# A change to a kernel

A Trainium2 kernel in raw Bass. Each change is traced through the code before it is run; then its result is given, and at the end why.

## The inputs

From the reference program:

~~~python
D_MODEL = 2048
BATCH = 1
SEQ = 512
DEPTH = 1
DEC_BATCH = 8
DEC_SEQ = 1
PAST_LEN = 4096
PAGE_SIZE = 128
D_HG = D_MODEL // 2
D_NSA = D_MODEL - D_HG
HG_DK = 128
HG_DV = 128
HG_HEADS = D_HG // HG_DK
HG_CHUNK = 32
NSA_DH = 64
NSA_HEADS = D_NSA // NSA_DH
NSA_KV_HEADS = 4
NSA_GROUP = NSA_HEADS // NSA_KV_HEADS
KV_DIM = NSA_KV_HEADS * NSA_DH
CMP_L = 32
CMP_D = 16
CMP_R = CMP_L // CMP_D
CMP_HID = 2 * NSA_DH
SLC_L = 64
N_SEL = 16
WINDOW = 512
SLC_QBLK = 16
WIN_QBLK = 128
D_IN = 4 * D_HG + 2 * D_NSA + 6 * KV_DIM + 3 * NSA_HEADS
ALPHA = (2.0 * DEPTH) ** 0.25
BETA = (8.0 * DEPTH) ** -0.25
LN_EPS = 1e-5
RMS_EPS = 1e-6
FORCED_SCORE = 1e4
kernel_name = 'hymba_hgrn2_nsa_decode_step'
_drawn_inputs = setup_inputs
def setup_inputs(seed: int = 0) -> dict:
    key = jax.random.key(seed)
    ks = jax.random.split(key, 16)
    nrm = jax.random.normal
    f32 = jnp.float32
    n_pages = PAST_LEN // PAGE_SIZE
    n_pool = (DEC_BATCH * n_pages * 5) // 4
    win_buf = min(WINDOW, PAST_LEN)
    x_prompt = nrm(ks[0], (BATCH, SEQ, D_MODEL), f32)
    x_sample = nrm(ks[1], (DEC_BATCH, DEC_SEQ, D_MODEL), f32)
    cache_kv = nrm(ks[2], (DEPTH, n_pool, PAGE_SIZE, 4, NSA_KV_HEADS, NSA_DH), f32)
    cache_win = nrm(ks[3], (DEPTH, DEC_BATCH, win_buf, 2, NSA_KV_HEADS, NSA_DH), f32)
    state_hgrn = 0.5 * nrm(ks[4], (DEPTH, DEC_BATCH, HG_HEADS, HG_DK, HG_DV), f32)
    page_table = jax.random.permutation(ks[5], n_pool)[:DEC_BATCH * n_pages].reshape(DEC_BATCH, n_pages).astype(jnp.int32)
    w_in = nrm(ks[6], (DEPTH, D_MODEL, D_IN), f32) * D_MODEL ** -0.5
    hg_lb = nrm(ks[7], (DEPTH + 1, D_HG), f32)
    hg_norm_g = 1.0 + 0.02 * nrm(ks[8], (DEPTH, D_HG), f32)
    cmp_w1 = nrm(ks[9], (DEPTH, 2, CMP_L, NSA_DH, CMP_HID), f32) * (CMP_L * NSA_DH) ** -0.5
    cmp_w2 = nrm(ks[10], (DEPTH, 2, CMP_HID, NSA_DH), f32) * CMP_HID ** -0.5
    cmp_pe = 0.5 * nrm(ks[11], (DEPTH, 2, CMP_L, NSA_DH), f32)
    w_out = nrm(ks[12], (DEPTH, D_MODEL, D_MODEL), f32) * (BETA * D_MODEL ** -0.5)
    ln_g = 1.0 + 0.02 * nrm(ks[13], (DEPTH, D_MODEL), f32)
    ln_b = 0.02 * nrm(ks[14], (DEPTH, D_MODEL), f32)
    return {'x_prompt': x_prompt, 'x_sample': x_sample, 'cache_kv': cache_kv, 'cache_win': cache_win,
            'state_hgrn': state_hgrn, 'page_table': page_table, 'w_in': w_in, 'hg_lb': hg_lb,
            'hg_norm_g': hg_norm_g, 'cmp_w1': cmp_w1, 'cmp_w2': cmp_w2, 'cmp_pe': cmp_pe,
            'w_out': w_out, 'ln_g': ln_g, 'ln_b': ln_b}
def setup_inputs(seed=0):
    import zlib
    import numpy as np
    out = dict(_drawn_inputs(seed))
    spreads = {}
    factors = {'cache_kv': 7.487, 'hg_norm_g': 8.0, 'ln_g': 2.755, 'ln_b': 2.788}
    for name, (base, spread) in spreads.items():
        noise = np.random.default_rng([zlib.crc32(name.encode()), seed]).standard_normal(out[name].shape)
        drawn = base * np.exp(spread * noise) if base else spread * noise
        out[name] = jnp.asarray(drawn.astype(out[name].dtype))
    for name, factor in factors.items():
        out[name] = (out[name] * factor).astype(out[name].dtype)
    return out
~~~

## The kernel

This version passes the check below. Parts that the changes do not touch are left out, as marked.

~~~python
from contextlib import ExitStack
import numpy as np
import concourse.bass as bass
from concourse import mybir
F32 = mybir.dt.float32
I32 = mybir.dt.int32
U32 = mybir.dt.uint32
ALU = mybir.AluOpType
ACT = mybir.ActivationFunctionType
AX_X = mybir.AxisListType.X
P = 128
D = 2048
KT = D // P
SEQ = 512
NB = 8
T = SEQ + NB
TH = T // 2
NQT = SEQ // P
HG = 8
KVH, G, DH = 4, 4, 64
CL, CD = 32, 16
# ... lines 22 to 26 left out
PSUB = SEQ // CD
PCMP = PSUB - 1
# ... lines 29 to 32 left out
SCALE = DH ** -0.5
# ... lines 34 to 49 left out
C_EPS = C_OWN + 256
# ... lines 51 to 66 left out
        for kind in range(2):
# ... lines 68 to 94 left out
    def sem(name):
        made.append(nc.alloc_semaphore(prefix + name))
        return made[-1]
# ... lines 98 to 105 left out
    def after(self, eng, s, n):
        eng.wait_ge(s, n + any(s is x for x in self.sems))
def hgrn_phase(nc, io, keep):
# ... lines 109 to 111 left out
    with ExitStack() as ctx:
        sb = lambda name, shape, dt=F32: ctx.enter_context(nc.sbuf_tensor(name, shape, dt))
        ps = lambda name, shape: ctx.enter_context(nc.psum_tensor(name, shape, F32))
        sem = _semaphores(nc, ctx)
        xT, w = keep["xT"], keep["w"]
        raw = [sb(n, [P, T]) for n in ("hfT", "hiT", "hqT", "hgT")]
        hf, hi, hq, hg = raw
        lbin = sb("lbin", [P, 2, HG])
        lbx = sb("lbx", [P, 5, HG])
        normg = sb("normg", [P, HG])
        hp = sb("hp", [P, 4])
        en, ep = sb("en", [P, T]), sb("ep", [P, T])
        fT, kT = sb("fT", [P, T]), sb("kT", [P, T])
# ... lines 125 to 132 left out
        kvn = sb("kvn", [NB, 2, P])
        Vbd = sb("Vbd", [NB, NB, P])
        osb, sq, rs, gg = sb("osb", [P, T]), sb("sq", [P, T]), sb("rs", [P, T]), sb("gg", [P, T])
        pj = [ps(f"pj{n}", [P, 2, 512]) for n in range(2)]
# ... lines 137 to 143 stand in the diff
        hp_ready = sem("hp_ready")
        exps, fk, fk1, lf, scan = sem("exps"), sem("fk"), sem("fk1"), sem("lf"), sem("scan")
        dlev, elev, xlev = sem("dlev"), sem("elev"), sem("xlev")
        dlast, elast, kd_r, qa_r = sem("dlast"), sem("elast"), sem("kd_r"), sem("qa_r")
# ... lines 148 to 156 left out
        after = leads.after
        block = ctx.enter_context(nc.Block())
        @block.gpsimd
        def _(pool):
# ... lines 161 to 169 stand in the diff
            sp.dma_start(const[:], io["const"]).then_inc(par_in, 16)
            sp.dma_start(masks[:], io["masks"]).then_inc(par_in, 16)
            sp.dma_start(keep["pgp"][:], io["pages"].rearrange("o (c g) -> (o c) g", g=NPAGE // 2)).then_inc(pgp_in, 16)
            def load(h, js):
                for j in js:
                    after(sp, proj, 4 * h + j - 1)
                    sp.dma_start(w[j % 2], io["w_in"][bass.ds(4 * h + j, 1)]
                                 .rearrange("a p k e -> p (a k) e")).then_inc(w_in[j % 2], 16)
            def load_kept(s):
                after(sp, proj, 4 * HG + s - 1)
                sp.dma_start(w[s % 2], io["w_in"][4 * HG + KV0 + s]).then_inc(w_in[s % 2], 16)
# ... lines 181 to 195 left out
            with sp.Fori(0, HG - 2) as i:
# ... lines 197 to 199 left out
            load(HG - 1, (2, 3))
            states(HG - 2, False)
            for s in range(4):
                load_kept(s)
            states(HG - 1, True)
            for s in range(4, 6):
                load_kept(s)
            for j in range(2):
                after(sp, w_in[j], 32 * HG + 48)
            after(sp, pgp_in, 16)
            after(sp, st_out, 16 * HG)
            after(sp, new_out, 16 * HG)
        @block.tensor
# ... lines 213 to 225 stand in the diff
                if end == KT:
                    mm.then_inc(proj, 1)
            def turn_values(h):
# ... lines 229 to 235 left out
                nc.tensor.transpose(pO[0:NB, 0:P], kT[:, SEQ:T], ident)
                nc.tensor.transpose(pO[0:NB, P:2 * P], hi[:, SEQ:T], ident).then_inc(s_t, 1)
# ... lines 238 to 254 left out
            def levels(h, c):
                if c == 0:
                    after(pe, xlev, 7 * h + 7)
                    after(pe, snew, h + 1)
                    after(pe, evac, 4 * h + 3)
                else:
                    after(pe, mk, 4 * h + c)
                cols = slice(c * P, (c + 1) * P)
                for n in range(NLEV):
                    left, right = (X[n], X[n]) if n < 7 else (kT, hq)
                    mm = nc.tensor.matmul(lev[:, n, :], left[:, cols], right[:, cols], start=True, stop=True)
                mm.then_inc(lv, 1)
# ... lines 267 to 282 left out
            def mean_squares(h):
                after(pe, sqs, h + 1)
                after(pe, mk, 4 * h + 4)
                nc.tensor.matmul(lev[:, 0:4, :], ones, sq[:, 0:SEQ], start=True, stop=True)
                nc.tensor.matmul(lev[:, 4, 0:NB], ones, sq[:, SEQ:T], start=True, stop=True).then_inc(ms, 1)
# ... lines 288 to 290 left out
            with pe.Fori(0, HG - 1) as i:
                project(i + 1, 0, 0, KT)
                turn_values(i)
                project(i + 1, 1, 0, 8)
                turn_decayed(i)
                project(i + 1, 1, 8, KT)
                state_terms(i)
                levels(i, 0)
                project(i + 1, 2, 0, 8)
                levels(i, 1)
                project(i + 1, 2, 8, 12)
                levels(i, 2)
                project(i + 1, 2, 12, KT)
                levels(i, 3)
                project(i + 1, 3, 0, 8)
                outputs(i)
                project(i + 1, 3, 8, KT)
                mean_squares(i)
            h = HG - 1
            project(HG, 0, 0, KT)
            turn_values(h)
            project(HG, 1, 0, 8)
            turn_decayed(h)
# ... lines 314 to 329 stand in the diff
                after(act, proj, 4 * h + j + 1)
                if free:
                    after(act, *free)
                nc.scalar.activation(raw[j][:].rearrange("p (a t) -> p a t", a=2), pj[j % 2][:, :, 0:TH],
                                     ACT.Copy).then_inc(evac, 1)
            def keep_strip(j):
                after(act, proj, 4 * HG + j + 1)
                nc.scalar.activation(keep["old"][:, j].rearrange("p (a t) -> p a t", a=2), pj[j % 2][:, :, 0:TH],
                                     ACT.Copy).then_inc(evac, 1)
            def first(h):
                after(act, evac, 4 * h + 1)
                after(act, fk, h)
                nc.scalar.activation(en[:], hf[:], ACT.Sigmoid)
                nc.scalar.activation(ep[:], hf[:], ACT.Sigmoid, scale=-1.0).then_inc(exps, 1)
                after(act, evac, 4 * h + 4)
                after(act, fin, h)
                nc.scalar.activation(gg[:], hg[:], ACT.Sigmoid).then_inc(eg, 1)
# ... lines 347 to 360 left out
            def norm(h):
                after(act, ms, h + 1)
                nc.scalar.activation(rs[:, 0:SEQ].rearrange("p (a b) -> p a b", a=4), lev[:, 0:4, :], ACT.Ln,
                                     scale=1.0 / P, bias=const[:, C_EPS:C_EPS + 1]).then_inc(lnm, 1)
                nc.scalar.activation(rs[:, SEQ:T], lev[:, 4, 0:NB], ACT.Ln,
                                     scale=1.0 / P, bias=const[:, C_EPS:C_EPS + 1]).then_inc(lnm, 1)
                after(act, lnm, 2 * h + 2)
                nc.scalar.activation(rs[:], rs[:], ACT.Exp, scale=-0.5).then_inc(rs_r, 1)
# ... lines 369 to 391 left out
        def _(v):
# ... lines 393 to 441 left out
            def decode_states(h):
# ... lines 443 to 450 left out
                nc.vector.tensor_tensor(Snew[:], Sold[:], spread(fT[:, SEQ:T], NB, P), ALU.mult).then_inc(sf, 1)
# ... lines 452 to 470 left out
            def finish(h):
# ... lines 472 to 475 left out
                nc.vector.tensor_copy(osb[:, SEQ:T], pM[:, 0, 0:NB]).then_inc(o_e, 1)
# ... lines 477 to 494 left out
    def __init__(self, eng, sem, i, n, plain=None):
        self.eng, self.sem, self.start, self.n, self.k, self.plain = eng, sem, i * n, n, 0, plain
# ... lines 497 to 507 left out
def middle_phase(nc, io, keep):
    const, oT, gS, qS, ngS = (keep[n] for n in ("const", "oT", "gS", "qS", "ngS"))
    xT, w = keep["xT"], keep["w"]
    w1, w2p, w2v, hb = keep["w1"], keep["w2p"], keep["w2v"], keep["hb"]
# ... lines 512 to 517 stand in the diff
        if i + 1 < STEPS:
            order.append(4 * HG + i + 1)
        order.append(4 * HG + NG0 + i)
    q_strip = lambda i: NKV + 1 if i == 0 else HEAD + 2 * (i - 1)
    ng_strip = lambda i: HEAD + 2 * i + (i + 1 < STEPS)
    share = {}
    for i in range(STEPS):
        if i + 1 < STEPS:
# ... lines 526 to 529 left out
        for u, (s, n) in enumerate(parts):
            a = done.get(s, 0)
            share[i * NU + u] = (s, a, a + n)
            done[s] = a + n
    with ExitStack() as ctx:
        sb = lambda name, shape, dt=F32: ctx.enter_context(nc.sbuf_tensor(name, shape, dt))
        ps = lambda name, shape: ctx.enter_context(nc.psum_tensor(name, shape, F32))
        sem = _semaphores(nc, ctx, "m_")
        old = keep["old"]
        Kr = sb("Kr", [P, 4, T])
# ... lines 540 to 542 left out
        q = [sb(f"mq{n}", [P, T]) for n in range(2)]
        ng = [sb(f"mng{n}", [P, T]) for n in range(2)]
        th = sb("th", [P, T])
        gN = sb("gN", [P, NQT, P])
        kcT, vc = sb("kcT_p", [P, 2, PCMP]), sb("vc_p", [32, KVH * DH])
        cs, cneg = sb("cs", [P, 2, NQT, 32]), sb("cneg", [P, NQT, 32])
        cmx, cden, crd = sb("cmx", [P, 2 * NQT]), sb("cden", [P, 2 * NQT]), sb("crd", [P, 2, NQT])
        pe_in = sb("pe_in", [P, 2, CL // 2])
        mx, nm = [sb(f"mx{n}", [P, 2]) for n in range(2)], [sb(f"nm{n}", [P, 2]) for n in range(2)]
        den, rd = [sb(f"den{n}", [P, 2]) for n in range(2)], [sb(f"rd{n}", [P, 2]) for n in range(4)]
        flat = old[:].rearrange("p s t -> p (s t)")
# ... lines 554 to 572 stand in the diff
        pagw, pagf = th[0:2 * NB, 0:P].rearrange("p (g s) -> p g s", g=NPAGE // 2), th[:, P:P + 2 * NB]
        row, X1 = keep["row"], keep["X1"]
        block = ctx.enter_context(nc.Block())
        def home(s):
            if s < NKV:
                kind, hp = divmod(s, 2)
                return (Kr[:, (kind - 2) + hp, :] if kind in (2, 4) else
                        old[:, {0: 0, 1: 2, 3: 4, 5: 6}[kind] + hp, :])
            if s == NKV:
                return bgT
            for i in range(STEPS):
# ... lines 584 to 587 left out
        def bank(s):
            return pS[0] if s < HEAD and s % 2 else pj
        def before(s):
            return s - 2 if s <= HEAD else s - 1
        def unit(U):
            i, u = divmod(U, NU)
            hp, g = divmod(i, G)
            br, qt = (None, None) if u == 0 else divmod(u - 1, NQT)
# ... lines 596 to 599 left out
        def _(sp):
            sp.dma_start(pe_in[:], io["pe"]).then_inc(par_in, 16)
            sp.dma_start(w1[:], io["w1"]).then_inc(par_in, 16)
            sp.dma_start(w2v[:], io["w2"]).then_inc(par_in, 16)
            def load(s):
                need(sp, proj, s - 1)
                sp.dma_start(w[s % 2], io["w_in"][order[s]]).then_inc(w_in[s % 2], 16)
# ... lines 607 to 623 left out
        def _(pe):
            def project(s, a, b):
                if a == 0:
                    need(pe, w_in[s % 2], 16 * (s // 2 - 2))
                    need(pe, evac, before(s) + 1)
                for k in range(a, b):
                    for n in range(2):
                        mm = nc.tensor.matmul(bank(s)[:, n, 0:TH], w[s % 2][:, k, :], xT[:, k, n * TH:(n + 1) * TH],
                                              start=(k == 0), stop=(k == KT - 1))
                if b == KT:
                    mm.then_inc(proj, 1)
                elif s == len(order) - 1:
                    mm.then_inc(x_read, 1)
            def page_rows():
                pe.wait_ge(pag_w, 1)
                nc.tensor.transpose(pS[1][:, 1, 400:400 + 2 * NB], pagw.rearrange("p g s -> p (g s)"),
                                    ident[0:2 * NB, 0:2 * NB]).then_inc(pag_t, 1)
            def turn(s):
                pe.wait_ge(evac, s + 1)
                need(pe, copied, s - 1)
                src, out = home(s), (pT, pO)[s % 2]
                for c in range(NQT):
                    mm = nc.tensor.transpose(out[:, c * P:(c + 1) * P], src[:, c * P:(c + 1) * P], ident)
                if s < NKV:
# ... lines 648 to 666 stand in the diff
                                          start=(n == 0), stop=(n == CL // 2 - 1))
                mm.then_inc(hid, 1)
            def compressed():
                pe.wait_ge(hs_r, 2)
                pe.wait_ge(w2s, 2)
                out = pS[1][:, 1]
                for hp in range(2):
                    for par in range(2):
                        nc.tensor.matmul(out[:, hp * 32:hp * 32 + PCMP], w2p[:, par, :], hs[:, 0, 2 * hp + par, :],
                                         start=(par == 0), stop=(par == 1))
                for h in range(KVH):
                    mm = nc.tensor.matmul(out[0:PCMP, 64 + h * DH:64 + (h + 1) * DH], hs[:, 1, h, :], w2v[:, 1, :],
                                          start=True, stop=True)
                mm.then_inc(kct, 1)
            def scores(U):
                i, hp, g, br, qt = unit(U)
# ... lines 683 to 689 left out
                for qr in range(NQT) if br is None else (qt,):
                    for par in range(2):
                        rows = slice(par * DH, (par + 1) * DH)
                        if br is None:
                            out, keys = pS[U % 2][:, par, 32 * qr:32 * qr + PCMP], kcT[rows, hp, :]
                        else:
                            n = (qt + 1) * P
                            out, keys = pS[U % 2][:, par, 0:n], Kr[rows, 2 * br + hp, 0:n]
                        mm = nc.tensor.matmul(out, q[i % 2][rows, qr * P:(qr + 1) * P], keys, start=True, stop=True)
# ... lines 699 to 705 stand in the diff
                if par == 0:
                    need(pe, pe_v, U)
                else:
                    pe.wait_ge(pe_a, U + 1)
                if br is None:
                    for qr in range(NQT):
                        mm = nc.tensor.transpose(pT[0:PCMP, qr * P:(qr + 1) * P], cs[:, par, qr, 0:PCMP], ident)
                else:
                    for c in range(qt + 1):
                        mm = nc.tensor.transpose(pT[:, c * P:(c + 1) * P], Pb[U % 3][:, par, c * P:(c + 1) * P], ident)
                mm.then_inc(pt, 1)
            def values(U):
                i, hp, g, br, qt = unit(U)
                pe.wait_ge(pe_a, U + 1)
                pe.wait_ge(pe_v, U + 1)
                if br is None:
                    need(pe, fin, i)
                    for par in range(2):
                        h = 2 * hp + par
                        mm = nc.tensor.matmul(pO[par * DH:(par + 1) * DH, :], vc[0:PCMP, h * DH:(h + 1) * DH],
                                              PTc[0:PCMP, par, :], start=True, stop=False)
# ... lines 727 to 735 left out
            for s in range(4, HEAD):
                project(s, 0, KT // 2)
                if s == 4:
                    page_rows()
# ... lines 740 to 747 stand in the diff
                    compressed()
                project(s, KT // 2, KT)
            for t in range(SLOTS):
                if t < STEPS * NU:
# ... lines 752 to 754 left out
                if mid > a:
                    project(s, a, mid)
                if 0 <= t - LAG_T < STEPS * NU:
                    turn_weights(t - LAG_T, 0)
                if b > mid:
                    project(s, mid, b)
                if 0 <= t - LAG_T < STEPS * NU:
                    turn_weights(t - LAG_T, 1)
                U = t - LAG_V
                if 0 <= U < STEPS * NU and U % NU in (0, NQT, 2 * NQT):
                    values(U)
        @block.scalar
        def _(act):
            def empty(s):
                act.wait_ge(proj, s + 1)
                for i in range(2, STEPS):
                    if s == q_strip(i):
                        act.wait_ge(s_p, NU * (i - 1))
# ... lines 773 to 776 left out
            def gates():
                act.wait_ge(turned, NKV + 1)
                nc.scalar.activation(gN[:].rearrange("p c n -> p (c n)"), pT[:], ACT.Sigmoid).then_inc(bg_s, 1)
                act.wait_ge(evac, NKV + 1)
                for n in range(3):
# ... lines 782 to 790 stand in the diff
                act.wait_ge(nm_r, U + 1)
                if br is None:
                    nc.scalar.activation(cs[:], cs[:], ACT.Exp, scale=SCALE).then_inc(p_e, 1)
                    return
                need(act, pt, 2 * (U - 2))
                n = (qt + 1) * P
                for par in range(2):
                    ins = nc.scalar.activation(Pb[U % 3][:, par, 0:n], pS[U % 2][:, par, 0:n], ACT.Exp,
                                               bias=nm[U % 2][:, par:par + 1], scale=SCALE,
                                               accum_out=den[U % 2][:, par:par + 1])
                ins.then_inc(p_e, 1)
            def empty_weights(U):
                i, hp, g, br, qt = unit(U)
                act.wait_ge(pt, 2 * U + 1)
                need(act, pv, 3 * (i - 1) + (0 if br is None else br + 1) + 1)
                if br is None:
                    nc.scalar.activation(PTc[0:PCMP, 0, :], pT[0:PCMP, :], ACT.Copy).then_inc(pe_a, 1)
                else:
                    nc.scalar.activation(blocks(br, 0, qt), pT[:, 0:(qt + 1) * P].rearrange("p (c n) -> p c n", n=P),
                                         ACT.Copy).then_inc(pe_a, 1)
            def bend(i):
                act.wait_ge(evac, ng_strip(i) + 1)
                need(act, ng_r, i)
                nc.scalar.activation(th[:], ng[i % 2][:], ACT.Tanh, scale=0.5).then_inc(th_r, 1)
            act.sem_inc(evac, 4)
            for s in range(4, HEAD):
                if s == 10:
                    act.wait_ge(bias_r, 1)
# ... lines 819 to 821 left out
            for t in range(SLOTS):
                if 0 <= t - LAG_T < STEPS * NU:
                    empty_weights(t - LAG_T)
                if t < STEPS * NU:
                    exps(t)
                s, a, b = share.get(t, (0, 0, 0))
                if b == KT:
                    empty(s)
                    for i in range(STEPS):
# ... lines 831 to 833 left out
        def _(pool):
            for n in range(2 * KVH):
                par = n % 2
                pool.wait_ge(evac, n // 2 + 1)
                rows = (home(n // 2)[par * DH:(par + 1) * DH, 0:SEQ].rearrange("p (n j a) -> p a j n", j=CD // 2, a=2))
# ... lines 839 to 844 stand in the diff
            for par in range(2):
                nc.gpsimd.tensor_copy(w2p[:, par, par * DH:(par + 1) * DH], w2v[:, 0, :]).then_inc(w2s, 1)
            def scale(U):
                i, hp, g, br, qt = unit(U)
                pool.wait_ge(rd_r, U + 1)
                for par in range(2):
                    if br is None:
                        nc.gpsimd.tensor_tensor(cs[:, par], cs[:, par],
                                                crd[:, par, :].unsqueeze(2).to_broadcast([P, NQT, 32]),
                                                ALU.mult).then_inc(sc_r, 1)
                    else:
                        p = Pb[U % 3][:, par, 0:(qt + 1) * P]
                        nc.gpsimd.tensor_scalar(p, p, rd[U % 4][:, par:par + 1], None, ALU.mult).then_inc(sc_r, 1)
            pairs = io["cache"].rearrange("g r (s d) -> (g r s) d", d=2 * KVH * DH)
            def page(r):
                if r < CD - 1:
                    pool.wait_ge(x_read, r + 1)
                else:
                    pool.wait_ge(proj, len(order))
                pool.indirect_dma_start(
                    out=X1[:, r, :], out_offset=None, in_=pairs,
# ... lines 866 to 872 stand in the diff
                        page(r)
        @block.vector
        def _(v):
# ... lines 876 to 879 left out
            def copy_rows(s):
                v.wait_ge(turned, s + 1)
                src = (pT, pO)[s % 2]
                V.tensor_copy(NV[:, :, s * P:(s + 1) * P], src[:].rearrange("p (c n) -> p c n", c=NQT)).then_inc(copied, 1)
# ... lines 884 to 894 stand in the diff
                out = pS[1][:, 1]
                V.tensor_copy(kcT[:], out[:, 0:64].rearrange("p (a n) -> p a n", a=2)[:, :, 0:PCMP]).then_inc(kc_r, 1)
                V.tensor_copy(vc[0:PCMP, :], out[0:PCMP, 64:320]).then_inc(kc_r, 1)
            def top(U):
                i, hp, g, br, qt = unit(U)
                b = U % 2
                v.wait_ge(s_p, U + 1)
                if br is None:
                    need(v, pt, 2 * (U - NU + 1))
                    s3 = cs[:].rearrange("p a q n -> p (a q) n")[:, :, 0:PCMP]
                    for par in range(2):
                        ins = V.tensor_tensor(cs[:, par, :, 0:PCMP],
                                              pS[b][:, par, 0:P].rearrange("p (q n) -> p q n", q=NQT)[:, :, 0:PCMP],
                                              cneg[:, :, 0:PCMP], ALU.add)
# ... lines 909 to 912 left out
                    V.tensor_tensor(s3, s3, cmx[:].unsqueeze(2).to_broadcast([P, 2 * NQT, PCMP]),
# ... lines 914 to 920 left out
                V.tensor_reduce(mx[b][:], pS[b][:, :, 0:n], AX_X, ALU.max).then_inc(m_x, 1)
                v.wait_ge(m_x, U + 1)
                V.tensor_scalar(nm[b][:], mx[b][:], -SCALE, None, ALU.mult).then_inc(nm_r, 1)
            def weigh(U):
                i, hp, g, br, qt = unit(U)
                gate = gN[:].rearrange("p q (n r g) -> p n g r q", n=4, r=8)
                v.wait_ge(p_e, U + 1)
                if br is None:
                    for par in range(2):
                        ins = V.tensor_tensor(cs[:, par], cs[:, par], cm, ALU.mult)
                    ins.then_inc(c_w, 1)
                    v.wait_ge(c_w, 3 * i + 1)
                    V.tensor_reduce(cden[:], cs[:].rearrange("p a q n -> p (a q) n")[:, :, 0:PCMP], AX_X,
                                    ALU.add).then_inc(c_w, 1)
                    v.wait_ge(c_w, 3 * i + 2)
                    V.tensor_scalar(cden[:], cden[:], 1.0, None, ALU.max).then_inc(c_w, 1)
                    v.wait_ge(c_w, 3 * i + 3)
                    V.reciprocal(crd[:].rearrange("p a q -> p (a q)"), cden[:]).then_inc(rd_a, 1)
                    v.wait_ge(rd_a, U + 1)
                    V.tensor_tensor(crd[:], crd[:], gate[:, 0, g, 2 * hp:2 * hp + 2, :], ALU.mult).then_inc(rd_r, 1)
                    return
                r = rd[U % 4]
# ... lines 943 to 948 stand in the diff
                need(v, pv, 3 * (i - 1) + (0 if br is None else br + 1) + 1)
                if br is None:
                    V.tensor_copy(PTc[0:PCMP, 1, :], pT[0:PCMP, :]).then_inc(pe_v, 1)
                else:
                    V.tensor_copy(blocks(br, 1, qt), pT[:, 0:(qt + 1) * P].rearrange("p (c n) -> p c n", n=P)
# ... lines 954 to 957 left out
            def finish(i):
                v.wait_ge(pv, 3 * i + 3)
                v.wait_ge(ng_r, i + 1)
                V.tensor_scalar(ngS[:, i, :], ng[i % 2][:, SEQ:T], 0.5, None, ALU.mult)
                V.scalar_tensor_tensor(oT[:, HG + i, 0:SEQ], pO[:], 0.5, ng[i % 2][:, 0:SEQ], ALU.mult,
                                       ALU.mult).then_inc(fin, 1)
            def query_rows(i):
                v.wait_ge(evac, q_strip(i) + 1)
                V.tensor_copy(qS[:, i, :], q[i % 2][:, SEQ:T])
            V.tensor_copy(pagw, keep["pgp"][:].unsqueeze(2).to_broadcast(
                [2 * NB, NPAGE // 2, P // (NPAGE // 2)])).then_inc(pag_w, 1)
            for s in range(NKV):
                copy_rows(s)
                if s == 2:
                    v.wait_ge(pag_t, 1)
                    V.tensor_scalar(pagf, pS[1][:, 1, 400:400 + 2 * NB], 2.0 * PAGE, const[:, C_SUB:C_SUB + 1],
                                    ALU.mult, ALU.add).then_inc(pag_f, 1)
                    v.wait_ge(pag_f, 1)
                    V.scalar_tensor_tensor(row[:], const[:, C_SLOT:C_SLOT + CD].unsqueeze(1).to_broadcast(
                        [P, 2 * NB, CD]), 2.0, pagf.unsqueeze(2).to_broadcast([P, 2 * NB, CD]), ALU.mult,
# ... lines 978 to 986 stand in the diff
                    compressed()
            v.wait_ge(cn, 2)
            v.wait_ge(bg_s, 1)
            for t in range(SLOTS):
                if 0 <= t - 1 < STEPS * NU:
                    weigh(t - 1)
                if t < STEPS * NU:
                    top(t)
                    if t % NU == 0:
                        query_rows(t // NU)
                if 0 <= t - LAG_T < STEPS * NU:
                    empty_weights(t - LAG_T)
                i, u = divmod(t, NU)
# ... lines 1000 to 1003 left out
def decode_output_phase(nc, io, keep):
    const, oT, gS, qS, ngS = (keep[n] for n in ("const", "oT", "gS", "qS", "ngS"))
    w1, w2p, w2v, hb = (keep[n] for n in ("w1", "w2p", "w2v", "hb"))
# ... lines 1007 to 1009 left out
    HSUB, HP = NSUB // 2, NPAGE // 2
# ... lines 1011 to 1016 left out
    with ExitStack() as ctx:
        sb = lambda name, shape, dt=F32: ctx.enter_context(nc.sbuf_tensor(name, shape, dt))
        ps = lambda name, shape: ctx.enter_context(nc.psum_tensor(name, shape, F32))
        sem = _semaphores(nc, ctx, "d_")
        X = [sb("Xr0", [P, CD, 2 * KVH * DH]), keep["X1"]]
        XT = [sb(f"XT{n}", [P, CD // 2, KVH, HSUB + 1]) for n in range(2)]
        hs2 = sb("hs2", [P, 2, KVH, HSUB])
        hs = [hs2[:, n] for n in range(2)]
# ... lines 1025 to 1049 left out
        pS = ps("dpS", [P, 1024])
# ... lines 1051 to 1057 left out
        flat = hs2[:].rearrange("p a h n -> p (a h n)")
# ... lines 1059 to 1061 left out
        x_in = [[sem("x_in0a"), sem("x_in0b")], keep["x_in1"]]
        edge = [sem("edge0"), sem("edge1")]
        w_in, w_out, new_in = sem("w_in"), sem("w_out"), sem("new_in")
        g_in, v_r, kn_r = sem("g_in"), sem("v_r"), sem("kn_r")
        tr, ev = [sem("tr0"), sem("tr1")], [sem("ev0"), sem("ev1")]
        hid, sgm, hs_r = ([sem(f"{n}{b}") for b in range(2)] for n in ("hid", "sgm", "hs"))
# ... lines 1068 to 1071 left out
        imp_r, imp, sc_r, rhs_r, ix, gi_r = (sem(n) for n in ("imp_r", "imp", "sc_r", "rhs_r", "ix", "gi_r"))
# ... lines 1073 to 1076 left out
        mm_r, yp_r, yq_r, ys_r, add_r, adds_r = (sem(n) for n in ("mm", "yp", "yq", "ys", "add", "adds"))
# ... lines 1078 to 1138 left out
        def _(sp):
            sp.dma_start(pages, io["pages"].to_broadcast([KVH, NB * NPAGE])).then_inc(pages_in, 16)
            def window(b):
# ... lines 1142 to 1145 left out
                sp.dma_start(Wt[0:112], win(0, 112)).then_inc(w_in, 16)
                sp.dma_start(Wt[112:127], win(112, 15)).then_inc(w_in, 16)
                sp.dma_start(Wt[127:128, 0:3], io["win"][b:b + 1, 509:512]).then_inc(w_in, 16)
                sp.dma_start(Wt[127:128, 3], new(1024, 512)).then_inc(w_in, 16)
                sp.dma_start(Vg[SL:SL + 1, NT - 1].rearrange("p h d -> p (h d)"), new(768, 256)).then_inc(new_in, 16)
                sp.wait_ge(w_in, 64 * b + 64)
# ... lines 1152 to 1167 left out
            for n in range(2):
                sp.wait_ge(hid[n], 2 * NB)
            for t in range(NQT):
                sp.dma_start(z[t], io["x"][t * P:(t + 1) * P]).then_inc(z_in, 16)
            sp.dma_start(gb, io["ln"].unsqueeze(0).to_broadcast([P, 2, D])).then_inc(gb_in, 16)
# ... lines 1173 to 1177 left out
            sp.dma_start(z[NQT][0:NB], io["x"][SEQ:T]).then_inc(z_in, 16)
# ... lines 1179 to 1191 left out
        def _(pool):
            pairs = cache.rearrange("g r (s d) -> (g r s) d", d=2 * KVH * DH)
            heads = cache.rearrange("g r (s d) -> (g r s) d", d=DH)
            for n in range(2):
                nc.gpsimd.memset(XT[n][:, :, :, HSUB:HSUB + 1], 0.0).then_inc(init, 1)
# ... lines 1197 to 1200 left out
            def rows(b, half, part):
# ... lines 1202 to 1205 left out
                for r in range(8 * part, 8 * part + 8):
# ... lines 1207 to 1209 left out
                    ).then_inc(x_in[half][part], 16)
# ... lines 1211 to 1235 left out
        def _(pe):
# ... lines 1237 to 1240 left out
            def turn(g, b, u):
                k, half = g % 2, half_of(g)
                a, hp, jg = u % 2, u // 2 % 2, u // 4
                if u % 4 == 0:
                    pe.wait_ge(x_in[half][jg], 128 * b + 128)
# ... lines 1246 to 1251 left out
            def product(p, g, n):
# ... lines 1253 to 1268 left out
                if n == NS - 1:
                    mm.then_inc(hid[g % 2], 1)
# ... lines 1271 to 1327 left out
            def values(b):
                pe.wait_ge(ptc_e, b + 1)
                pe.wait_ge(sc_r, b + 1)
# ... lines 1331 to 1359 left out
            def chosen_scores(b):
# ... lines 1361 to 1365 left out
                scores_of(b, pS, KgT, NSLC - 512, 512).then_inc(ss, 1)
            def newest(b, hp):
                if hp == 0:
                    pe.wait_ge(w_in, 64 * b + 64)
# ... lines 1370 to 1373 left out
            def newest_scores(b):
# ... lines 1375 to 1377 left out
                scores_of(b, pS, KwT, WIN).then_inc(sw, 1)
# ... lines 1379 to 1433 left out
        def empty(eng, g, b, u):
# ... lines 1435 to 1441 left out
            if u < 2:
                need(eng, hid[g % 2], 2 * b + g // 2)
                if g >= 2:
                    rows = slice(n * DH, (n + 1) * DH)
                    copy(XT[g % 2][rows, :, :, HSUB:HSUB + 1], XT[g % 2][rows, :, :, 0:1]).then_inc(edge[n], 1)
# ... lines 1447 to 1474 left out
        def _(act):
            A = nc.scalar.activation
            def end(p, g):
# ... lines 1478 to 1481 left out
                act.wait_ge(hid[g % 2], 2 * p + g // 2 + 1)
                need(act, k2_e, 4 * p + g - 1)
                A(hs[g % 2].rearrange("p a n -> p (a n)"), pH[g % 2][:], ACT.Sigmoid,
                  bias=hb[:, g % 2:g % 2 + 1]).then_inc(sgm[g % 2], 1)
# ... lines 1486 to 1503 left out
            def root(n, t, m):
                act.wait_ge(mv_r, n + 1)
                A(mv[0:m, t, 2:3], mv[0:m, t, 1:2], ACT.Ln, bias=const[0:m, C_EPS + 1:C_EPS + 2]).then_inc(ln_r, 1)
                act.wait_ge(ln_r, n + 1)
                A(mv[0:m, t, 3:4], mv[0:m, t, 2:3], ACT.Exp, scale=-0.5).then_inc(rs_r, 1)
# ... lines 1509 to 1523 left out
        def _(v):
# ... lines 1525 to 1573 left out
            def sums(b):
                c = chains["b", b]
                v.wait_ge(imp, b + 1)
                V.tensor_copy(sc[:, 1:NBLK - 1], pK[0:KVH, 1:NBLK - 1]).then_inc(sc_r, 1)
                v.wait_ge(sc_r, b + 1)
# ... lines 1579 to 1739 left out
def build(nc, io):
    with ExitStack() as ctx:
        def tile(stack, name, shape, dt=F32):
            keep[name] = stack.enter_context(nc.sbuf_tensor(name, shape, dt))
# ... lines 1744 to 1750 left out
        tile(ctx, "w1", [P, 2, CL // 2, 2 * DH])
        tile(ctx, "w2v", [P, 2, DH])
        tile(ctx, "w2p", [P, 2, P])
        tile(ctx, "hb", [P, 2])
# ... lines 1755 to 1757 left out
        tile(ctx, "xT", [P, KT, T])
        keep["X1"] = keep["xT"][:].rearrange("p k t -> p (k t)")[:, 0:CD * 2 * KVH * DH].rearrange(
            "p (r e) -> p r e", r=CD)
        keep["x_in1"] = [nc.alloc_semaphore(f"x_in1_kept{n}") for n in range(2)]
# ... lines 1762 to 1820 left out
    io = {n: nc.dram_tensor("d_" + n, a.shape, mybir.dt.from_np(a.dtype), kind="ExternalInput").ap()
          for n, a in arrays.items()}
# ... lines 1823 to 1832 left out
~~~

## The check

Each version is built for the chip and then run in the instruction-level simulator with its race detector on. The run must end, and the outputs must be finite and agree with the reference within bounds. A version can fail by a data race, a semaphore race, a deadlock, NaN or inf, wrong values, a read of memory that it has not written, or a refusal by the build. The simulator fills memory that was never written with NaN and refuses most reads of bytes that still belong to an earlier tile.

## Change 1, to the kernel above

~~~diff
--- before.py
+++ after.py
@@ -137,7 +137,8 @@
         lev = ps("lev", [P, NLEV, P])
         pO = ps("pO", [P, 512])
         pM = ps("pM", [P, NQT, P])
-        x_in, par_in, pgp_in = [sem(f"x_in{a}") for a in range(4)], sem("par_in"), sem("pgp_in")
+        x_in, par_in, pgp_in = [sem(f"x_in{a}") for a in range(8)], sem("par_in"), sem("pgp_in")
+        w_first = [sem(f"w_first{a}") for a in range(3)]
         w_in = [sem("w_in0"), sem("w_in1")]
         proj, evac = sem("proj"), sem("evac")
         lb_m, lb_s, lb_e, lb_r = sem("lb_m"), sem("lb_s"), sem("lb_e"), sem("lb_r")
@@ -161,9 +162,11 @@
             leads.give(pool)
         @block.sync
         def _(sp):
-            sp.dma_start(w[0], io["w_in"][0]).then_inc(w_in[0], 16)
             for a in range(4):
-                sp.dma_start(xT[:, 4 * a:4 * a + 4], io["xT"][:, 4 * a:4 * a + 4]).then_inc(x_in[a], 16)
+                sp.dma_start(w[0][:, 4 * a:4 * a + 4], io["w_in"][0][:, 4 * a:4 * a + 4]).then_inc(
+                    w_first[a] if a < 3 else w_in[0], 16)
+                for k in (4 * a, 4 * a + 2):
+                    sp.dma_start(xT[:, k:k + 2], io["xT"][:, k:k + 2]).then_inc(x_in[k // 2], 16)
             sp.dma_start(w[1], io["w_in"][1]).then_inc(w_in[1], 16)
             sp.dma_start(lbin[:], io["hg_lb"]).then_inc(par_in, 16)
             sp.dma_start(normg[:], io["norm_g"]).then_inc(par_in, 16)
@@ -213,13 +216,17 @@
         def _(pe):
             def project(h, j, first, end):
                 b = j % 2
+                entry = isinstance(h, int) and h == 0 and j == 0
                 if first == 0:
-                    after(pe, w_in[b], 32 * h + 16 * (j // 2 + 1))
+                    if not entry:
+                        after(pe, w_in[b], 32 * h + 16 * (j // 2 + 1))
                     if not (isinstance(h, int) and 4 * h + j < 2):
                         after(pe, evac, 4 * h + j - 1)
                 for k in range(first, end):
-                    if isinstance(h, int) and h == 0 and j == 0 and k % 4 == 0:
-                        after(pe, x_in[k // 4], 16)
+                    if entry and k % 4 == 0:
+                        after(pe, w_first[k // 4] if k < 12 else w_in[0], 16)
+                    if entry and k % 2 == 0:
+                        after(pe, x_in[k // 2], 16)
                     for a in range(2):
                         mm = nc.tensor.matmul(pj[b][:, a, 0:TH], w[b][:, k, :], xT[:, k, a * TH:(a + 1) * TH],
                                               start=(k == 0), stop=(k == KT - 1))
@@ -314,16 +321,18 @@
             project(HG, 1, 8, KT)
             state_terms(h)
             levels(h, 0)
-            project(HG, 2, 0, 8)
+            project(HG, 2, 0, 4)
             levels(h, 1)
+            project(HG, 2, 4, 8)
+            levels(h, 2)
             project(HG, 2, 8, 12)
-            levels(h, 2)
+            levels(h, 3)
             project(HG, 2, 12, KT)
-            levels(h, 3)
-            project(HG, 3, 0, 8)
+            project(HG, 3, 0, 3)
             outputs(h)
+            project(HG, 3, 3, 8)
+            mean_squares(h)
             project(HG, 3, 8, KT)
-            mean_squares(h)
         @block.scalar
         def _(act):
             def empty(h, j, free=None):
@@ -512,6 +521,7 @@
     ident = const[:, C_ID:C_ID + P]
     STEPS, NU = 2 * G, 1 + 2 * NQT
     SLOTS, LAG_T, LAG_V = STEPS * NU + 3, 2, 3
+    OWN = (STEPS - 1) * NU + 2
     HEAD = NKV + 2
     order = [4 * HG + KV0 + s for s in range(NKV)] + [4 * HG + BG0, 4 * HG]
     for i in range(STEPS):
@@ -554,19 +564,19 @@
         Pb = [flat[:, n * 1024:(n + 1) * 1024].rearrange("p (a n) -> p a n", a=2) for n in range(3)]
         PTc = flat[0:32, 3072:4096].rearrange("p (a n) -> p a n", a=2)
         flat = PT[:].rearrange("p b a n -> p (b a n)")
-        sg, hs = (flat[:, a:a + 8 * PCMP].rearrange("p (a h n) -> p a h n", a=2, h=KVH) for a in (2048, 2304))
-        bgT = flat[:, 2560:2560 + T]
-        XT = flat[:, 0:2 * KVH * CD // 2 * PSUB].rearrange("p (a h j n) -> p a h j n", a=2, h=KVH, j=CD // 2)
+        sg, hs = (flat[:, a:a + 8 * PCMP].rearrange("p (a h n) -> p a h n", a=2, h=KVH) for a in (2560, 2816))
+        bgT = flat[:, 3072:3072 + T]
+        XT = flat[:, 0:2 * (KVH + 1) * CD // 2 * PSUB].rearrange("p (a h j n) -> p a h j n", a=2, h=KVH + 1, j=CD // 2)
         pj = ps("mpj", [P, 2, 512])
         pS = [ps(f"mpS{n}", [P, 2, 512]) for n in range(2)]
         pT, pO = ps("mpT", [P, 512]), ps("mpO", [P, 512])
         w_in, par_in, proj, evac = [sem("w_in0"), sem("w_in1")], sem("par_in"), sem("proj"), sem("evac")
         turned, copied, new_c, bg_s = sem("turned"), sem("copied"), sem("new_c"), sem("bg_s")
         rows_out, new_out = sem("rows_out"), sem("new_out")
-        xc, w2z, w2s, bias, bias_r = sem("xc"), sem("w2z"), sem("w2s"), sem("bias"), sem("bias_r")
+        xc, w2z, w2s, bias_r = sem("xc"), sem("w2z"), sem("w2s"), sem("bias_r")
         hid, hsig, hs_r, kct, kc_r = sem("hid"), sem("hsig"), sem("hs_r"), sem("kct"), sem("kc_r")
         s_p, m_d, m_x, nm_r, p_e = sem("s_p"), sem("m_d"), sem("m_x"), sem("nm_r"), sem("p_e")
-        c_w, rd_a, rd_r, sc_r, pt = sem("c_w"), sem("rd_a"), sem("rd_r"), sem("sc_r"), sem("pt")
+        c_w, rd_a, rd_r, sc_r, sc_v, pt = (sem(n) for n in ("c_w", "rd_a", "rd_r", "sc_r", "sc_v", "pt"))
         pe_a, pe_v, pv, th_r, ng_r, fin = sem("pe_a"), sem("pe_v"), sem("pv"), sem("th_r"), sem("ng_r"), sem("fin")
         cn = sem("cn")
         pag_w, pag_t, pag_f, row_r, x_read = sem("pag_w"), sem("pag_t"), sem("pag_f"), sem("row_r"), sem("x_read")
@@ -648,19 +658,12 @@
                     need(pe, new_c, s // 4)
                     mm = nc.tensor.transpose(pS[1][0:NB, 0, (s % 4) * P:(s % 4 + 1) * P], src[:, SEQ:T], ident)
                 mm.then_inc(turned, 1)
-            def biases():
-                pe.wait_ge(par_in, 48)
-                pe.wait_ge(pag_f, 1)
-                for kind in range(2):
-                    for n in range(CL // 2):
-                        mm = nc.tensor.matmul(pS[1][:, 1, kind:kind + 1], w1[:, kind, n, :], pe_in[:, kind, n:n + 1],
-                                              start=(n == 0), stop=(n == CL // 2 - 1))
-                mm.then_inc(bias, 1)
             def hidden(kind):
                 if kind == 0:
-                    pe.wait_ge(xc, 4 * KVH)
-                    pe.wait_ge(bias_r, 1)
-                out = pS[1][:, 1, 0:256].rearrange("p (a h n) -> p a h n", a=2, h=KVH)
+                    pe.wait_ge(xc, 4 * KVH + 3)
+                    pe.wait_ge(par_in, 48)
+                    pe.wait_ge(pag_f, 1)
+                out = pS[1][:, 1, 0:320].rearrange("p (a h n) -> p a h n", a=2, h=KVH + 1)
                 for n in range(CL // 2):
                     r, jp = divmod(n, CD // 2)
                     mm = nc.tensor.matmul(out[:, kind, :, 0:PCMP], w1[:, kind, n, :], XT[:, kind, :, jp, r:r + PCMP],
@@ -699,7 +702,10 @@
                 mm.then_inc(s_p, 1)
             def turn_weights(U, par):
                 i, hp, g, br, qt = unit(U)
-                pe.wait_ge(sc_r, 2 * U + par + 1)
+                if U < OWN:
+                    pe.wait_ge(sc_r, 2 * U + par + 1)
+                else:
+                    pe.wait_ge(sc_v, 2 * (U - OWN) + par + 1)
                 if U == 0 and par == 0:
                     pe.wait_ge(copied, NKV)
                     pe.wait_ge(bg_s, 1)
@@ -740,8 +746,6 @@
                     for k in range(3):
                         turn(k)
                 turn(s - 1)
-                if s == 5:
-                    biases()
                 if s in (7, 8):
                     hidden(s - 7)
                 if s == 10:
@@ -782,9 +786,9 @@
                     nc.scalar.activation(gS[0:16, n, :], bgT[32 * n:32 * n + 16, SEQ:T], ACT.Sigmoid)
             def hidden():
                 act.wait_ge(hid, 2)
-                out = pS[1][:, 1, 0:256].rearrange("p (a h n) -> p a h n", a=2, h=KVH)
+                out = pS[1][:, 1, 0:320].rearrange("p (a h n) -> p a h n", a=2, h=KVH + 1)
                 for kind in range(2):
-                    nc.scalar.activation(sg[:, kind], out[:, kind, :, 0:PCMP], ACT.Sigmoid,
+                    nc.scalar.activation(sg[:, kind], out[:, kind, 0:KVH, 0:PCMP], ACT.Sigmoid,
                                          bias=hb[:, kind:kind + 1]).then_inc(hsig, 1)
             def exps(U):
                 i, hp, g, br, qt = unit(U)
@@ -839,6 +843,12 @@
                 for a in range(2):
                     nc.gpsimd.tensor_copy(XT[a * DH:(a + 1) * DH, n // KVH, n % KVH], rows[:, a]).then_inc(xc, 1)
                     pool.wait_ge(xc, 2 * n + a + 1)
+            nc.gpsimd.memset(XT[:, :, KVH], 0.0).then_inc(xc, 1)
+            pool.wait_ge(xc, 4 * KVH + 1)
+            pool.wait_ge(par_in, 48)
+            for kind in range(2):
+                nc.gpsimd.tensor_copy(XT[:, kind, KVH, :, 0:2],
+                                      pe_in[:, kind].rearrange("p (r j) -> p j r", r=2)).then_inc(xc, 1)
             nc.gpsimd.memset(w2p[:], 0.0).then_inc(w2z, 1)
             pool.wait_ge(w2z, 1)
             pool.wait_ge(par_in, 48)
@@ -866,7 +876,8 @@
                     in_offset=bass.IndirectOffsetOnAxis(ap=row[:, 1, r:r + 1], axis=0)).then_inc(keep["x_in1"][r // 8], 16)
             pool.wait_ge(row_r, 1)
             for U in range(STEPS * NU):
-                scale(U)
+                if U < OWN:
+                    scale(U)
                 u = U - (STEPS - 1) * NU
                 if 1 <= u:
                     for r in range(2 * u if u > 1 else 0, min(2 * u + 2, CD)):
@@ -884,11 +895,13 @@
                 if s % 4 == 3:
                     V.tensor_copy(kvn[:, (s - 3) * P:(s + 1) * P], pS[1][0:NB, 0, :]).then_inc(new_c, 1)
             def hidden():
-                out = pS[1][:, 1, 0:256].rearrange("p (a h n) -> p a h n", a=2, h=KVH)
+                out = pS[1][:, 1, 0:320].rearrange("p (a h n) -> p a h n", a=2, h=KVH + 1)
+                v.wait_ge(hid, 2)
+                V.tensor_copy(hb[:].unsqueeze(2), out[:, :, KVH, 0:1]).then_inc(bias_r, 1)
                 v.wait_ge(bias_r, 1)
                 for kind in range(2):
                     v.wait_ge(hsig, 2)
-                    V.scalar_tensor_tensor(hs[:, kind], out[:, kind, :, 0:PCMP], hb[:, kind:kind + 1],
+                    V.scalar_tensor_tensor(hs[:, kind], out[:, kind, 0:KVH, 0:PCMP], hb[:, kind:kind + 1],
                                            sg[:, kind], ALU.add, ALU.mult).then_inc(hs_r, 1)
             def compressed():
                 v.wait_ge(kct, 1)
@@ -943,6 +956,11 @@
                 V.reciprocal(r[:], den[U % 2][:]).then_inc(rd_a, 1)
                 v.wait_ge(rd_a, U + 1)
                 V.tensor_tensor(r[:], r[:], gate[:, 1 + br, g, 2 * hp:2 * hp + 2, qt], ALU.mult).then_inc(rd_r, 1)
+                if U >= OWN:
+                    v.wait_ge(rd_r, U + 1)
+                    for par in range(2):
+                        p = Pb[U % 3][:, par, 0:(qt + 1) * P]
+                        V.tensor_scalar(p, p, r[:, par:par + 1], None, ALU.mult).then_inc(sc_v, 1)
             def empty_weights(U):
                 i, hp, g, br, qt = unit(U)
                 v.wait_ge(pt, 2 * U + 2)
@@ -978,9 +996,6 @@
                         ALU.add).then_inc(row_r, 1)
                 if s == 5:
                     V.tensor_copy(keep["ksS"][:], Kr[:, 0:2, SEQ:T])
-                if s == 4:
-                    v.wait_ge(bias, 1)
-                    V.tensor_copy(hb[:], pS[1][:, 1, 0:2]).then_inc(bias_r, 1)
                 if s == 8:
                     hidden()
                 if s == 10:
~~~

### Trace

1. The hunks, in order.
 - `x_in` grows from 4 to 8 semaphores and `w_first` adds 3.
 - SP loads strip 0 in four pieces and `xT` in eight.
 - `project` waits piecewise on entry.
 - PE's last head is reordered: `levels`, `outputs`, `mean_squares`, strips 2 and 3.
 - `OWN` is new.
 - `sg`, `hs`, `bgT` move inside `PT`, and `XT` gains a fifth head row.
 - Semaphore `bias` goes, `sc_v` comes.
 - `biases()` goes, and `hidden` writes 320 columns of `pS[1][:, 1]`.
 - `turn_weights` waits on `sc_v` from `OWN` on.
 - ACT's `hidden` takes a new view.
 - Pool fills `XT[:, :, KVH]`.
 - Pool skips `scale` from `OWN` on.
 - DVE copies `hb` inside `hidden`.
 - DVE scales the late weights.

2. Entry loads. For a=0..3, SP writes `w[0][:, 4a:4a+4]` and `xT[:, 4a:4a+2]`, `xT[:, 4a+2:4a+4]`, with x_in indices 0..7. PE at k=0 waits w_first[0] and x_in[0]; at k=2 x_in[1]; at k=8 w_first[2] and x_in[4]; at k=12 w_in[0]≥16 and x_in[6]; at k=14 x_in[7]. Each early semaphore carries one DMA, so 16 means that piece has fully landed. Could w_in[0] mix two DMAs in flight? The next load of w[0] waits for proj 1, which follows all of strip 0's matmuls. Its total is still 16 per strip, so the later `32 * h + 16 * (j // 2 + 1)` and `32 * HG + 48` hold.

3. Is `entry` true anywhere else? In the loop h is `i + 1`, a loop value and not an int, and in the tail h is 8. Skipping the w_in wait touches only strip (0,0). Any split call with first > 0 meets no wait inside the k loop; it relies on the waits of its strip's call with first == 0. Seven more semaphores in this phase count against the 256 on the core, of which some are reserved; the total cannot be formed from the printed lines.

4. Tail of PE. `project(HG, 2, ...)` runs 0-4, 4-8, 8-12, 12-16 and `project(HG, 3, ...)` 0-3, 3-8, 8-16. Every k appears once, start at 0 and stop at 15. The interleaved matmuls go to `lev`, `pO`, `pM`, so the open groups in `pj` keep their bits.

5. Can the reordering deadlock? proj 35 now comes after `levels(h, 3)`, which waits for mk 31, and proj 36 after `mean_squares`, which waits for sqs 8 and mk 32. A cycle would need ACT or DVE to wait for proj 35 or 36 before producing mk 31, or for proj 36 before sqs 8. The printed `keep_strip` and `norm` show ACT waiting on proj and ms. `finish` copies `osb` on DVE. ACT's tail order and the producers of mk and sqs are left out, so this stays a residual risk. Within the printed lines, `norm` gets ms earlier than before, whichever side of `keep_strip(3)` it stands on.

6. Layout in `PT`. XT needs 2·5·8·32 = 2560 elements, 0..2559. `sg` is 2560..2807 (248), `hs` 2816..3063, `bgT` 3072..3591. None overlap. Does `PT` reach 3592? Its declaration is left out. `blocks` for two branches, two parities and ten causal 128-blocks calls for at least 5120, since the pv wait in `empty_weights` keeps one buffer per branch. That fits.

7. Do later PT writes hit live `bgT`? ACT reads it in `gates`. The first block writes follow pt, which follows the scaling, which follows `p_e` from ACT's exps. ACT is strict FIFO as the Trainium skill's TensorE page states for queue order; the call site of `gates` is unseen. PE's turn of `bgT` precedes bg_s. XT and `hs` are read by PE before its own slots begin. The move of `bgT` opens no new path.

8. Bias through the fifth row. n = 8r + jp. Column 0 of head row KVH reads `XT[:, kind, 4, jp, r]`. Pool writes `pe_in[:, kind].rearrange("p (r j) -> p j r", r=2)` to columns 0:2, so element (jp, r) is pe[8r + jp], which is pe[n]. The sum over n is the old bias. At n=0, 7, 8, 15: (0,0), (7,0), (0,1), (7,1), all right. Columns 2..31 are zeros from the memset, finite. The moving operand is [128, 5, 31], 155 columns; kind 1 lands at 160..319, inside one 512-column bank.

9. Counts on xc: 16 from the copies, 17 after the memset, 19 after two copies; PE waits `4 * KVH + 3` = 19. Pool waits for 17 before overwriting the zeroed columns, and for par_in 48 before reading `pe_in`. The two copies touch different kinds, so they need no order. PE itself waits par_in 48 for `w1`.

10. PSUM bank `pS[1][:, 1]`. DVE reads columns 400..415 and raises pag_f; PE's `hidden(0)` waits pag_f 1, which replaces the wait lost with `biases()`. Kind 1's start clears bits of kind 0's finished group, not data, as the Trainium skill's PSUM page says. Then DVE waits hid 2, copies `out[:, :, KVH, 0:1]` ([128,2,1]) to `hb`, raises bias_r and waits for it. ACT waits bias_r at s=10 before what should be its `hidden` (left out); that keeps ACT's read apart from DVE's read of the same bank. DVE reads again after hsig 2, and `compressed` on PE waits hs_r 2. Every pair is ordered.

11. Does bias_r being later stall the head? ACT stops at s=10 until DVE has passed `copy_rows(8)`, needing turned 9. PE issues turn(8) at s=9, needing evac 9 from ACT's s=8, already done. hid 2 comes at PE's s=8. PE at s=10 needs evac 9 for the projection and evac 10 for turn(9), both before ACT's stop, then hs_r 2, which follows bias_r and hsig. No cycle.

12. Late scaling. OWN = 7·9+2 = 65, so units 65..71 are u=2..8, never the compressed one. Pool scales to U=64, sc_r reaching 130; PE's last sc_r wait is 2·64+2 = 130. DVE raises sc_v twice per unit: at 65 PE waits 1, 2; at 68 7, 8; at 71 13, 14, the full 14. DVE waits rd_r U+1 before using `r` as a pointer scalar, covering the same-engine stale scalar hazard. `Pb[U % 3]` was filled before p_e U+1. The in-place tensor_scalar overlaps its input exactly.

13. Could `rd[65 % 4]` be rewritten while Pool reads it? Pool's last use of slot 1 was unit 61, and DVE already waited pt for 61 in slot 63. DVE slot order: weigh(t-1) gives sc_v for t-1, PE turns it at slot t+1, DVE empties it at slot t+1. No wait runs backwards.

14. Pool runs ahead with pages now that scaling is gone. Was the scaling a hidden guard? `page(r)` waits x_read r+1, or proj for r=15. X1 row r ends at 512(r+1), inside xT rows 0..r, so the guard suffices if each x_read step is one k. The shares are left out, but U=64 already asked pages 0..3 under those waits alone.

15. Weighing. The riskiest new access is DVE's `hb` copy out of the shared bank, closed by `v.wait_ge(hid, 2)` and ACT's bias_r wait. Remaining doubt lies in the unseen tail order of ACT (deadlock) and in unseen x_read shares (race). The forecast is that the version passes.

Verdict before the run: it passes the check (chance of passing: 83 in 100).

### Result

The version passed the check. It also gave the right result on a Trainium2 chip.

## Why change 1 passed

A near version failed with a semaphore race:

~~~text
SemaphoreRace: DVE (I-5302) increments semaphore 130:m_sc_r from 130 to 131 and is not ordered after PE (I-3264)'s wait for it >= 129, which can be met by Pool (I-4214) (incremented it to 129) and also by this update: on hardware the wait may pass after either.
~~~

From that version to this one:

~~~diff
--- before.py
+++ after.py
@@ -577,5 +577,5 @@
         hid, hsig, hs_r, kct, kc_r = sem("hid"), sem("hsig"), sem("hs_r"), sem("kct"), sem("kc_r")
         s_p, m_d, m_x, nm_r, p_e = sem("s_p"), sem("m_d"), sem("m_x"), sem("nm_r"), sem("p_e")
-        c_w, rd_a, rd_r, sc_r, pt = sem("c_w"), sem("rd_a"), sem("rd_r"), sem("sc_r"), sem("pt")
+        c_w, rd_a, rd_r, sc_r, sc_v, pt = (sem(n) for n in ("c_w", "rd_a", "rd_r", "sc_r", "sc_v", "pt"))
         pe_a, pe_v, pv, th_r, ng_r, fin = sem("pe_a"), sem("pe_v"), sem("pv"), sem("th_r"), sem("ng_r"), sem("fin")
         cn = sem("cn")
@@ -703,5 +703,8 @@
             def turn_weights(U, par):
                 i, hp, g, br, qt = unit(U)
-                pe.wait_ge(sc_r, 2 * U + par + 1)
+                if U < OWN:
+                    pe.wait_ge(sc_r, 2 * U + par + 1)
+                else:
+                    pe.wait_ge(sc_v, 2 * (U - OWN) + par + 1)
                 if U == 0 and par == 0:
                     pe.wait_ge(copied, NKV)
@@ -958,5 +961,5 @@
                     for par in range(2):
                         p = Pb[U % 3][:, par, 0:(qt + 1) * P]
-                        V.tensor_scalar(p, p, r[:, par:par + 1], None, ALU.mult).then_inc(sc_r, 1)
+                        V.tensor_scalar(p, p, r[:, par:par + 1], None, ALU.mult).then_inc(sc_v, 1)
             def empty_weights(U):
                 i, hp, g, br, qt = unit(U)
~~~

The easiest place to break was the handover of late weight scaling from Pool to DVE. With `OWN` = 7·9 + 2 = 65, Pool scales units 0 to 64 and raises `sc_r` to 130. DVE scales 65 to 71 and raises `sc_v` to 14.

In the near version DVE's scaling also ended in `.then_inc(sc_r, 1)`. PE's wait for at least 129 is `2 * U + par + 1` at U = 64, par = 0, and Pool's increment to 129 is meant to meet it. DVE's first increment, 130 to 131, belongs to unit 65. `weigh(65)` runs in DVE's slot 66, ahead of `empty_weights(64)`, so no earlier `pt` wait puts DVE after PE's wait for unit 64. Hence the message's "is not ordered after PE (I-3264)'s wait". The rule is the checker's, in the message: an increment that can also meet a wait must be ordered after it, or after the increments that the wait counts; DVE's was ordered after neither.

Here `pe.wait_ge(sc_v, 2 * (U - OWN) + par + 1)` and `.then_inc(sc_v, 1)` give each semaphore one producing engine. Pool alone meets `sc_r` waits and DVE alone meets `sc_v` waits. DVE's own `rd_r` wait precedes its use of `r`. The chip run was right too.

The trace in hindsight. Step 12 decided it: its counts are right (130 on `sc_r`, 14 on `sc_v`), but it never asked why one shared semaphore would fail, and step 15 ranked the `hb` copy as riskiest instead.

Step 14 is false in "under those waits alone": U = 64 is below `OWN`, so `scale(64)`, with its wait for `rd_r` 65, still runs before pages 0 to 3.

Steps 5, 7, 10 and 14 leaned on left-out lines: ACT's and DVE's tail order, the call sites of `gates` and ACT's `hidden`, and the `x_read` shares. Step 6 inferred the size of `PT`. The pass settles, for this version, the doubts about a deadlock in the tail, the `x_read` race and the size of `PT`.

To carry over. When part of a series of increments moves to another engine, check whether the new engine's first increment is ordered, for every wait that the old engine's last increments should meet, after the wait or after the increments that it counts; if it is ordered after neither, a semaphore of its own with counts restarted from zero keeps the waits unambiguous.
